# A change to a kernel

A Trainium2 kernel in raw Bass. Each change is traced through the code before it is run; then its result is given, and at the end why.

## The inputs

From the reference program:

~~~python
D_MODEL = 1024
BATCH = 1
SEQ = 256
DEPTH = 2
GRID_W = 64
CTX_LEN = 256
EPS = 1e-6
HEAD_DIM = 64
ATT_HEADS = D_MODEL // 128
ATT_KV_HEADS = ATT_HEADS // 4
ATT_GROUP = ATT_HEADS // ATT_KV_HEADS
WINDOW = 128
BLOCK = 128
ROPE_THETA = 10000.0
ATT_W = ATT_HEADS * HEAD_DIM
KV_W = ATT_KV_HEADS * HEAD_DIM
GLA_HEADS = D_MODEL // 256
GLA_DK = 64
GLA_DV = 64
GLA_LOWRANK = 16
GLA_TAU = 16.0
GLA_CHUNK = 64
GLA_KW = GLA_HEADS * GLA_DK
GLA_VW = GLA_HEADS * GLA_DV
CONV_CH = D_MODEL // 4
CONV_K = 3
MIX_W = ATT_W + GLA_VW + CONV_CH
IN_SIZES = (ATT_W, KV_W, KV_W, GLA_KW, GLA_KW, GLA_VW, GLA_VW, GLA_VW, GLA_LOWRANK, GLA_LOWRANK, CONV_CH, CONV_CH, CONV_CH)
IN_W = ATT_W + 2 * KV_W + 2 * GLA_KW + 3 * GLA_VW + 2 * GLA_LOWRANK + 3 * CONV_CH
D_FF = ((8 * D_MODEL // 3 + 127) // 128) * 128
N_EXPERTS = 8
TOP_K = 2
D_FF_EXPERT = D_FF // 2
N_DENSE = (DEPTH + 1) // 2
N_MOE = DEPTH // 2
kernel_name = 'hybrid_parallel_heads_dit_block'
F32 = jnp.float32
def setup_inputs(seed: int = 0) -> dict:
    key = jax.random.key(seed)
    ks = jax.random.split(key, 24)
    D = D_MODEL
    nrm = lambda k, shape, s: jax.random.normal(k, shape, F32) * s
    return {
        'x': nrm(ks[0], (BATCH, SEQ, D), 1.0),
        'c': nrm(ks[1], (BATCH, D), 1.0),
        'ctx': nrm(ks[2], (BATCH, CTX_LEN, D), 1.0),
        'c_ctx': nrm(ks[3], (D,), 1.0),
        'w_mod': nrm(ks[4], (DEPTH, D, 6 * D), 0.5 * D ** -0.5),
        'b_mod': nrm(ks[5], (DEPTH, 6 * D), 0.02),
        'norm1_g': 1.0 + nrm(ks[6], (DEPTH, D), 0.05),
        'norm2_g': 1.0 + nrm(ks[7], (DEPTH, D), 0.05),
        'w_in': nrm(ks[8], (DEPTH, D, IN_W), D ** -0.5),
        'w_out': nrm(ks[9], (DEPTH, MIX_W, D), MIX_W ** -0.5),
        'attn_sink': nrm(ks[10], (DEPTH, ATT_HEADS), 0.5),
        'gla_w2_f': nrm(ks[11], (DEPTH, GLA_LOWRANK, GLA_KW), GLA_LOWRANK ** -0.5),
        'gla_b_f': nrm(ks[12], (DEPTH, GLA_KW), 0.5),
        'gla_w2_b': nrm(ks[13], (DEPTH, GLA_LOWRANK, GLA_KW), GLA_LOWRANK ** -0.5),
        'gla_b_b': nrm(ks[14], (DEPTH, GLA_KW), 0.5),
        'gla_norm_g': 1.0 + nrm(ks[15], (DEPTH, GLA_DV), 0.05),
        'conv_w': nrm(ks[16], (DEPTH, CONV_K, CONV_CH), CONV_K ** -0.5),
        'ffn_w_gu': nrm(ks[17], (N_DENSE, D, 2 * D_FF), D ** -0.5),
        'ffn_w_down': nrm(ks[18], (N_DENSE, D_FF, D), D_FF ** -0.5),
        'router_w': nrm(ks[19], (N_MOE, D, N_EXPERTS), D ** -0.5),
        'expert_w_gu': nrm(ks[20], (N_MOE, N_EXPERTS, D, 2 * D_FF_EXPERT), D ** -0.5),
        'expert_w_down': nrm(ks[21], (N_MOE, N_EXPERTS, D_FF_EXPERT, D), D_FF_EXPERT ** -0.5),
        'final_norm_g': 1.0 + nrm(ks[22], (D,), 0.05),
    }
def setup_inputs(seed=0):
    import zlib
    import numpy as np
    out = dict(_drawn_inputs(seed))
    spreads = {}
    factors = {'attn_sink': 27.296, 'gla_norm_g': 3.801}
    for name, (base, spread) in spreads.items():
        noise = np.random.default_rng([zlib.crc32(name.encode()), seed]).standard_normal(out[name].shape)
        drawn = base * np.exp(spread * noise) if base else spread * noise
        out[name] = __import__('jax').numpy.asarray(drawn.astype(out[name].dtype))
    for name, factor in factors.items():
        out[name] = (out[name] * factor).astype(out[name].dtype)
    return out
~~~

## The kernel

This version passes the check below. Parts that the changes do not touch are left out, as marked.

~~~python
from contextlib import ExitStack
import numpy as np
import concourse.bass as bass
from concourse import mybir
F32 = mybir.dt.float32
F32R = mybir.dt.float32r
I32 = mybir.dt.int32
U32 = mybir.dt.uint32
ALU = mybir.AluOpType
ACT = mybir.ActivationFunctionType
AX = mybir.AxisListType
P = 128
D = 1024
KT = D // P
CTX, LAT = 256, 256
T = CTX + LAT
# ... lines 17 to 19 left out
HEADS, HD = 8, 64
AT = HEADS * HD // P
CH = 64
# ... lines 23 to 27 left out
NE = 8
MODT = 6 * D // P
# ... lines 30 to 37 left out
def build(nc, d, out):
    ctx = ExitStack()
    with ctx:
        def sb(name, shape, dt=F32, stack=ctx):
            return stack.enter_context(nc.sbuf_tensor(name, shape, dt))
# ... lines 43 to 45 left out
        xT = sb("xT", [P, KT, T])
        ident = sb("ident", [P, P])
# ... lines 48 to 54 left out
        iota = sb("iota", [P, NE])
# ... lines 56 to 67 left out
        router = sb("router", [P, KT, NE])
        mod = sb("mod", [P, LAYERS, 2 * MODT])
# ... lines 70 to 83 left out
        logits = sb("logits", [P, 2, NE])
        top = sb("top", [P, 2, 8])
        topi = sb("topi", [P, 2, 8], U32)
# ... lines 87 to 92 stand in the diff
        region.close()
        gtt = sb("gtt", [P, 2, GT, T])
        gqp = sb("gqp", [P, 2, GT, T])
# ... lines 96 to 98 left out
        region = ExitStack()
# ... lines 100 to 102 left out
        region.close()
        region = ExitStack()
        htm = sb("htm", [P, 2, D], F32, region)
# ... lines 106 to 128 stand in the diff
        lk = sb("lk", [P, GT, T], F32, region)
        lq = sb("lq", [P, GT, T], F32, region)
# ... lines 131 to 134 left out
        cx = sb("cx", [P, 2, 2, LAT + 2], F32, region)
# ... lines 136 to 145 left out
        region = ExitStack()
        outT = sb("outT", [P, KT, LAT], F32, region)
# ... lines 148 to 155 left out
        ps = ctx.enter_context(nc.psum_tensor("ps", [P, 8, 512], F32))
        def sem(name):
            return ctx.enter_context(nc.semaphore(name))
# ... lines 159 to 205 left out
        mixlo = sems("mixlo", LAYERS)
# ... lines 207 to 219 left out
        alo_ready = sems("alo_ready", LAYERS)
# ... lines 221 to 231 left out
        moe_const = sem("moe_const")
        sel_ready = sem("sel_ready")
        pos_done = sem("pos_done")
        passes_ready = sem("passes_ready")
        htm_done = sem("htm_done")
        htm_out = sem("htm_out")
        pair_ready = sem("pair_ready")
# ... lines 239 to 251 stand in the diff
        act_order = sem("act_order")
        dve_order = sem("dve_order")
        def pairs(n0, n1):
            return [("mod", n // (MODT // 2), n % (MODT // 2) * 2 + h) for n in range(n0, n1) for h in range(2)]
# ... lines 256 to 274 left out
        weights0 = [p for p, unit in enumerate(stream0) if unit[0] != "mod"]
# ... lines 276 to 318 left out
        def _(sp):
# ... lines 320 to 347 left out
            sp.wait_ge(passes_ready, 1)
# ... lines 349 to 400 left out
        def att_tiles(l):
            return [2, 3] if l else [2, 3, 0, 1]
# ... lines 403 to 409 left out
        def _(pe):
# ... lines 411 to 503 left out
            def gla(l):
                reads = list(gla_reads(l))
                n_u = n_at = n_o = 0
                for dr in range(2):
# ... lines 508 to 524 left out
                    for step, t in enumerate(gla_tiles(dr)):
# ... lines 526 to 529 left out
                        for c in range(2):
                            for h in range(4):
                                p, hh = h // 2, h % 2
                                mm = nc.tensor.matmul(
# ... lines 534 to 543 left out
                        for p in range(GT):
                            mm = nc.tensor.matmul(ps[:, n_at % 2, 2 * p * P:2 * (p + 1) * P],
# ... lines 546 to 564 left out
                        for ci, c in enumerate(gla_chunks(dr)):
                            for h in range(4):
                                p, hh = h // 2, h % 2
                                o0 = h * P + hh * CH
                                mm = nc.tensor.matmul(
# ... lines 570 to 573 left out
                        mm.then_inc(o_done[l], 1)
                        n_o += 1
                pe.wait_ge(o_out[l], n_o)
                for j in range(AT + 1):
                    src = aq[:, j, CTX:T] if j < AT else ak[:, CTX:T]
                    mm = nc.tensor.matmul(ps[:, j // 2, (j % 2) * LAT:(j % 2) * LAT + LAT], rot[:, :], src,
                                          start=True, stop=True)
                mm.then_inc(rot_done[l], 1)
# ... lines 582 to 585 left out
                for f in range(GT):
                    for n, t in enumerate(reads):
                        mm = nc.tensor.transpose(ps[:, 4 + f, t * P:(t + 1) * P],
                                                 gb[:, n // 2, (n % 2) * 256 + f * P:(n % 2) * 256 + (f + 1) * P],
                                                 ident[:, :])
                    mm.then_inc(yT_done[l], 1)
            def attention(l):
# ... lines 593 to 604 left out
                def turn(i):
                    if i == 1:
                        pe.wait_ge(mixlo[l], GT)
# ... lines 608 to 610 left out
                    for k in range(keys(i)):
                        mm = nc.tensor.transpose(ps[:, 3 + i % 2, k * P:(k + 1) * P],
                                                 prob[:, i % 3, k * P:(k + 1) * P], ident[:, :])
                    mm.then_inc(pT_done[l], 1)
                def pv(i):
                    n, h = i // HEADS, i % HEADS
                    pe.wait_ge(pT_out[l], i + 1)
                    if h == 0 and n >= 2:
                        pe.wait_ge(alo_ready[l], n - 1)
                    kv = CH * (h % 2)
                    for k in range(keys(i)):
                        mm = nc.tensor.matmul(ps[kv:kv + HD, 5 + n % 2, h // 2 * P:(h // 2 + 1) * P],
                                              vt[:, k, kv:kv + HD], probT[:, i % 2, k * P:(k + 1) * P],
                                              start=(k == 0), stop=(k == keys(i) - 1))
                    mm.then_inc(pv_done[l], 1)
# ... lines 626 to 636 left out
            def out_projection(l):
# ... lines 638 to 640 left out
                pe.wait_ge(mixlo[l], 4)
                pe.wait_ge(p_ready[l], HEADS * n_att)
                def attended(k):
                    if k < AT:
                        pe.wait_ge(alo_ready[l], n_att)
# ... lines 646 to 656 left out
            def ffn(l, v0, blocks):
                c0 = q_col(l)
                with pe.Fori(0, blocks) as i:
# ... lines 660 to 669 left out
                    for m in range(KT):
# ... lines 671 to 674 left out
                        if m >= 2:
                            pe.wait_ge(down_out[l], i * KT + m)
# ... lines 677 to 701 stand in the diff
                    pe.wait_ge(flo_ready[1], i * FJ + (j - 1))
# ... lines 703 to 708 stand in the diff
                with pe.Fori(0, n_pass) as i:
                    pe.wait_ge(hs_ready, i + 1)
                    for j in range(FJ):
                        for half in range(2):
# ... lines 713 to 716 left out
                            for kk in range(4):
# ... lines 718 to 720 left out
                                nc.tensor.matmul(o, hs_hi[:, k, :], wl, start=False, stop=False)
                                mm = nc.tensor.matmul(o, hs_lo[:, k, :], wh, start=False, stop=(k == KT - 1))
# ... lines 723 to 735 stand in the diff
                        s = v % H
                        for j, c, n, w in pieces[u]:
# ... lines 738 to 743 left out
                            mm = nc.tensor.matmul(o, elo[:, j, :], whi[:, s, w:w + n], start=False,
                                                  stop=(j == FJ - 1), skip_group_check=True)
                        mm.then_inc(split_used, 1)
# ... lines 747 to 756 stand in the diff
                    norm_sum(0, 2 * n - 4)
                    norm_sum(0, 2 * n - 3)
# ... lines 759 to 771 left out
            for k in range(KT):
                pe.wait_ge(hlo_done, KT * 3 + k + 1)
                for part in (hhi, hlo):
                    mm = nc.tensor.matmul(ps[0:NE, 7, 0:LAT], router[:, k, :], part[:, k, CTX:T].bitcast(F32),
                                          start=(k == 0 and part is hhi), stop=(k == KT - 1 and part is hlo))
            mm.then_inc(lgT_done, 1)
            for t in range(2):
                for k in range(KT):
                    for part in (hhi, hlo):
                        mm = nc.tensor.matmul(ps[:, 2 * t + k // 4, (k % 4) * P:(k % 4 + 1) * P],
                                              part[:, k, CTX + t * P:CTX + (t + 1) * P].bitcast(F32), ident[:, :],
                                              start=(part is hhi), stop=(part is hlo))
                mm.then_inc(htm_done, 1)
                if t == 0:
                    pe.wait_ge(lgT_out, 1)
                    for n in range(2):
                        mm = nc.tensor.transpose(ps[:, 7, n * NE:(n + 1) * NE], lgT[:, n * P:(n + 1) * P],
                                                 ident[0:NE, 0:NE])
                    mm.then_inc(lg_done, 1)
            pe.wait_ge(sel_ready, 1)
            pe.wait_ge(moe_const, 32)
# ... lines 793 to 798 left out
            pe.wait_ge(htm_out, 2)
# ... lines 800 to 803 left out
        def _(act):
            done = [0]
            def then(ins):
                done[0] += 1
                ins.then_inc(act_order, 1)
                act.wait_ge(act_order, done[0])
            act.dma_start(c_raw[:, :], d["c"]).then_inc(c_in, 16)
            act.dma_start(ident[:, :], d["ident"]).then_inc(ident_in, 16)
            act.dma_start(xT[:, :, :], d["x"]).then_inc(x_in, 16)
            def hi(v):
                split_hi(act, v, cols_of(v))
            def mod_rows(n):
                if n % 2:
# ... lines 817 to 820 left out
                    nc.scalar.activation(modrow[:, g % 2, :], ps[:, 7, :], ACT.Copy).then_inc(modrow_out, 1)
            def norm_squares(n, k):
# ... lines 823 to 826 left out
                nc.scalar.activation(sq[:, k % 2, c0:T], xT[:, k, c0:T], ACT.Square).then_inc(sq_ready, 1)
# ... lines 828 to 832 left out
            def norm_hi(n):
                c0 = first_col(n)
                for k in range(KT):
                    act.wait_ge(hf_ready, KT * n + k + 1)
                    nc.scalar.activation(hhi[:, k, c0:T], hf[:, k % 2, c0:T], ACT.Copy).then_inc(hhi_done, 1)
# ... lines 838 to 899 left out
            def gla(l):
                reads = list(gla_reads(l))
                n_o = 0
                for dr in range(2):
# ... lines 904 to 906 left out
                    for p in range(GT):
# ... lines 908 to 910 left out
                        for c in range(2):
                            rows = slice(c * CH, (c + 1) * CH)
                            ins = nc.scalar.activation(gkt[rows, :, c, p * P:(p + 1) * P],
                                                       ps[rows, 4 * dr + p, :].rearrange("p (t n) -> p t n", t=NTT),
                                                       ACT.Copy)
                        ins.then_inc(kt_out[l], 1)
# ... lines 917 to 919 left out
                    for step, t in enumerate(gla_tiles(dr)):
                        if l == 0:
                            mod_rows(PAIR_GLA + NTT * dr + step)
                        if t in reads:
                            act.wait_ge(o_done[l], n_o + 1)
                            nc.scalar.activation(
                                go[:, t, 256 * dr:256 * dr + 256].rearrange("p (g b n) -> p g b n", b=2, n=CH),
                                ps[:, 2 + n_o % 2, :].rearrange("p (g b n) -> p g b n", g=2, n=CH)[:, :, ::3, :],
                                ACT.Copy).then_inc(o_out[l], 1)
# ... lines 929 to 946 left out
            def attention(l):
# ... lines 948 to 957 left out
                for i in range(n_items + 4):
# ... lines 959 to 970 left out
                    if 2 <= i < n_items + 2:
# ... lines 972 to 975 left out
                        nc.scalar.activation(probT[:, j % 2, 0:keys(j) * P], ps[:, 3 + j % 2, 0:keys(j) * P],
                                             ACT.Copy).then_inc(pT_out[l], 1)
# ... lines 978 to 988 left out
            def ffn(l, v0, blocks):
                c0 = q_col(l)
                with act.Fori(0, blocks) as i:
                    for r in range(BLOCK):
# ... lines 993 to 999 left out
                        if r < 2 * FJ and r % 2 == 1:
                            act.wait_ge(fh_ready[l], i * FJ + (j + 1))
                            nc.scalar.activation(fhi[:, j, c0:T], hf[:, j % 2, c0:T], ACT.Copy
# ... lines 1003 to 1006 left out
            def slots_hi(i):
                act.wait_ge(gather_done, i + 1)
                nc.scalar.activation(hs_hi[:, :, :].rearrange("p k n -> p (k n)"),
                                     ps[:, 6:8, :].rearrange("p b n -> p (b n)"), ACT.Copy).then_inc(hs_half, 1)
            def act_hi(i, j):
                act.wait_ge(aT_done, i * FJ + (j + 1))
# ... lines 1013 to 1020 stand in the diff
                with act.Fori(0, n_pass) as i:
                    for r in range(BLOCK):
                        j = r // 2
                        if r < 2 * FJ and r % 2 == 1:
                            act.wait_ge(split_used, i * BLOCK + (v0 + r + 1))
                            if j >= 2:
                                act.wait_ge(fh_ready[1], i * FJ + (j - 1))
                            nc.scalar.activation(esg[:, j % 2, :], ps[:, j % 2, 0:P], ACT.Silu
                                                 ).then_inc(sg_ready[1], 1)
# ... lines 1030 to 1045 stand in the diff
            act.wait_ge(init_done, 1)
            for n in range(START_PAIRS):
                mod_rows(n)
# ... lines 1049 to 1067 left out
            act.wait_ge(mixlo[1], 4)
            act.wait_ge(alo_ready[1], len(att_tiles(1)))
            for dst, name in ((slots, "slots"), (before, "before")):
                act.dma_start(dst[:], d[name]).then_inc(moe_const, 16)
            out_projection(1)
            act.wait_ge(lgT_done, 1)
            nc.scalar.activation(lgT[:, :], ps[0:NE, 7, 0:LAT], ACT.Copy).then_inc(lgT_out, 1)
            for t in range(2):
# ... lines 1076 to 1081 stand in the diff
            for k in range(KT):
                norm_squares(4, k)
            norm_scale(4)
        @block.gpsimd
        def _(pool):
# ... lines 1087 to 1092 left out
            def ffn(l, blocks):
                c0 = q_col(l)
                with pool.Fori(0, blocks) as i:
                    for j in range(FJ):
# ... lines 1097 to 1102 stand in the diff
                    rows = slice(CH * (1 - n), CH * (2 - n))
                    for buf in (gqp[rows, n, :, :], gqb[rows, n, :, :], gkt[rows, :, n, :]):
                        ins = nc.gpsimd.memset(buf, 0.0)
                ins.then_inc(zeroed[l], 1)
                pool.wait_ge(y_ready[l], 1)
                for n in range(2):
                    ins = nc.gpsimd.memset(akz[CH * (1 - n):CH * (2 - n), n, :], 0.0)
                ins.then_inc(zeroed[l], 1)
            for name, dst in CONSTS(locals_=dict(
                    rot=rot, cos=cos, sin=sin, amask=amask, gmask=gmask, reset=reset, iota=iota, b_mod=b_mod,
# ... lines 1113 to 1115 left out
            norm_lo(0)
            zeros(0)
            norm_lo(1)
# ... lines 1119 to 1125 stand in the diff
            done = [0]
            def then(ins):
                done[0] += 1
                ins.then_inc(dve_order, 1)
                dve.wait_ge(dve_order, done[0])
# ... lines 1131 to 1133 left out
            def mods_in(n):
                for g in range(taken[0], n):
                    l, m = g // (MODT // 4), g % (MODT // 4)
                    dve.wait_ge(modT_done, g + 1)
                    then(V.tensor_reduce(modsum[:, g % 2, :].rearrange("p (m j) -> p m j", j=2),
                                         ps[:, MOD_BANK(g), :].rearrange("p (m s n) -> p m n s", m=4, s=4
                                                                         )[:, :, 0:2, :], AX.X, ALU.add))
                    V.tensor_tensor(mod[:, l, 8 * m:8 * m + 8], modsum[:, g % 2, :], b_mod[:, l, 8 * m:8 * m + 8],
                                    ALU.add).then_inc(mod_out, 1)
# ... lines 1143 to 1146 left out
            def make_gain(l, which):
                m0 = 2 * (KT + 3 * KT * which)
                then(V.scalar_tensor_tensor(gain[:, l, which, :], mod[:, l, m0:m0 + 2 * KT], 1.0,
                                            norm_g[:, l, which, :], ALU.add, ALU.mult))
            def kinds_of(c0):
                return [(0, 0, CTX), (1, CTX, T)] if c0 == 0 else [(1, CTX, T)]
            def norm_apply(n):
# ... lines 1154 to 1156 left out
                for k in range(KT):
# ... lines 1158 to 1160 left out
                    for kind, a, b in kinds_of(c0):
                        sh = 2 * (3 * KT * which + k) + kind
                        ins = V.tensor_scalar(hf[:, k % 2, a:b], xn[:, k % 2, a:b],
                                              gain[:, l, which, 2 * k + kind:2 * k + kind + 1],
                                              mod[:, l, sh:sh + 1], ALU.mult, ALU.add)
                        if kind == 1:
                            ins.then_inc(hf_ready, 1)
            def projection(l):
                c0 = q_col(l)
                for n, (kind, _l, f) in enumerate(PROJ_STAGE[l]):
# ... lines 1171 to 1175 left out
                    if kind == "fm" and SX <= f < AQ:
# ... lines 1177 to 1182 left out
                        V.tensor_tensor(cx[:, g, s0:2, 1:LAT + 1],
                                        ps[:, f % 2, c0:T].rearrange("p (s n) -> p s n", n=LAT),
                                        s_c[:, g, c0:T].rearrange("p (s n) -> p s n", n=LAT),
                                        ALU.mult).then_inc(cx_out[l], 1)
# ... lines 1187 to 1203 left out
            def logits_min(l, dr):
                for p in range(GT):
                    dve.wait_ge(abs_done[l], 2 * dr + p + 1)
                    ins = V.tensor_scalar(gt2[dr][:, p, :], ps[:, 2 + 2 * dr + p, :], gla_b[:, l, dr, p:p + 1], 0.0,
                                          ALU.add, ALU.min)
                    if p == GT - 1 and dr:
                        ins.then_inc(z_out[l], 1)
# ... lines 1211 to 1238 left out
            def queries(l, dr, dst):
                c0 = q_col(l)
                for n in range(2):
                    rows = slice(CH * n, CH * (n + 1))
                    ins = V.scalar_tensor_tensor(dst[rows, n, :, c0:T], gt1[dr][rows, :, c0:T], HD ** -0.5,
# ... lines 1244 to 1267 left out
            def gla(l):
# ... lines 1269 to 1271 left out
                for dr in range(2):
# ... lines 1273 to 1283 left out
                    for step, t in enumerate(gla_tiles(dr)):
# ... lines 1285 to 1295 left out
                        for ci, c in enumerate(gla_chunks(dr)):
                            for p in range(GT):
                                col = p * NCH + 2 * t + c
                                ins = V.scalar_tensor_tensor(
# ... lines 1300 to 1323 left out
                V.tensor_tensor(yv, o4[:, :, 0:256], o4[:, :, 256:512], ALU.add).then_inc(y_ready[l], 1)
            def attention(l):
# ... lines 1326 to 1339 left out
                for kv in range(2):
                    rows = slice(kv * HD, (kv + 1) * HD)
                    V.tensor_tensor(akz[rows, kv, CTX:T], rt1[rows, 0:LAT], rt2[rows, 0:LAT], ALU.add)
                    ins = V.tensor_copy(akz[rows, kv, 0:CTX], ak[rows, 0:CTX])
                ins.then_inc(akz_ready[l], 1)
                c0 = q_col(l)
                for f in range(GT):
                    dve.wait_ge(mixhi[l], f + 1)
                    V.scalar_tensor_tensor(hlo[:, AT + f, c0:T], ps[:, 4 + f, c0:T], gla_g[:, l:l + 1],
                                           hhi[:, AT + f, c0:T].bitcast(F32), ALU.mult, ALU.subtract
                                           ).then_inc(mixlo[l], 1)
                for f in range(2):
                    dve.wait_ge(mixhi[l], GT + f + 1)
                    V.tensor_tensor(hlo[:, AT + GT + f, c0:T], s_b[:, f, c0:T],
                                    hhi[:, AT + GT + f, c0:T].bitcast(F32), ALU.subtract).then_inc(mixlo[l], 1)
                def keys(i):
                    return 4 if tiles[i // HEADS] >= 2 else 2
                def tail(n):
                    dve.wait_ge(ahi_ready[l], n + 1)
                    t = tiles[n]
                    V.tensor_tensor(hlo[:, 0:AT, t * P:(t + 1) * P],
                                    ps[:, 5 + n % 2, :].rearrange("p (j n) -> p j n", j=AT),
                                    hhi[:, 0:AT, t * P:(t + 1) * P].bitcast(F32), ALU.subtract
                                    ).then_inc(alo_ready[l], 1)
                for i in range(n_items + 4):
                    if i >= 11 and i % 8 == 3:
                        tail((i - 11) // 8)
                    if i < n_items:
# ... lines 1368 to 1373 left out
                        V.tensor_scalar(negm[:, i:i + 1], mx[:, i:i + 1], -(HD ** -0.5), negsink[:, l, h:h + 1],
                                        ALU.mult, ALU.min).then_inc(negm_ready[l], 1)
                    if 1 <= i <= n_items:
# ... lines 1377 to 1380 left out
                        V.tensor_scalar(prob[:, j % 3, 0:keys(j) * P], prob[:, j % 3, 0:keys(j) * P],
                                        rden[:, j:j + 1], None, ALU.mult).then_inc(pn_ready[l], 1)
                    if l == 0 and 1 <= i <= n_items and i % 2 == 0:
                        mod_step(PAIR_ATT + i // 2 - 1)
            def out_projection(l):
# ... lines 1386 to 1393 left out
                for m in range(KT):
                    dve.wait_ge(split_used, v0 + m + 1)
                    for kind, a, b in kinds_of(c0):
                        g = 2 * (2 * KT + m) + kind
                        ins = V.scalar_tensor_tensor(xT[:, m, a:b], ps[:, m % 2, a:b], mod[:, l, g:g + 1],
                                                     xT[:, m, a:b], ALU.mult, ALU.add)
                        if kind == 1:
                            ins.then_inc(x_mixed[l], 1)
                    lo(v0 + m + H)
                norm_apply(2 * l + 1)
            def ffn(l, v0, blocks):
                c0 = q_col(l)
                dve.sem_inc(down_out[l], 1)
                with dve.Fori(0, blocks) as i:
                    for r in range(BLOCK):
                        if r < 2 * FJ and r % 2 == 1:
# ... lines 1410 to 1414 left out
                            V.tensor_tensor(hf[:, j % 2, c0:T], ps[:, 2 + j % 2, c0:T], sg[:, j % 2, c0:T],
                                            ALU.mult).then_inc(fh_ready[l], 1)
                        if r >= 2 * FJ:
                            m = r - 2 * FJ
                            dve.wait_ge(split_used, i * BLOCK + (v0 + r + 1))
                            for kind, a, b in kinds_of(c0):
                                g = 2 * (5 * KT + m) + kind
                                ins = V.scalar_tensor_tensor(xT[:, m, a:b], ps[:, 4 + m % 2, a:b],
                                                             mod[:, l, g:g + 1], xT[:, m, a:b],
                                                             ALU.mult, ALU.add)
                            ins.then_inc(down_out[l], 1)
# ... lines 1426 to 1431 stand in the diff
                                          ALU.is_equal)
                ins.then_inc(pair_ready, 1)
# ... lines 1434 to 1438 left out
                                ).then_inc(hs_ready, 1)
            def act_lo(i, j):
# ... lines 1441 to 1455 stand in the diff
                        j = r // 2
                        if r < 2 * FJ and r % 2 == 1:
                            dve.wait_ge(sg_ready[1], i * FJ + (j + 1))
                            if j >= 2:
                                dve.wait_ge(aT_done, i * FJ + (j - 1))
                            V.tensor_tensor(eact[:, j % 2, :], esg[:, j % 2, :], ps[:, j % 2, P:2 * P], ALU.mult
                                            ).then_inc(fh_ready[1], 1)
# ... lines 1463 to 1483 stand in the diff
            dve.wait_ge(const_in, 16 * N_CONST)
            then(V.tensor_scalar(negsink[:, :, :], sink[:, :, :], -1.0, None, ALU.mult))
# ... lines 1486 to 1500 left out
            norm_apply(2)
            projection(1)
# ... lines 1503 to 1511 stand in the diff
            for t in range(2):
                then(V.max(top[:, t, :], logits[:, t, :]))
                then(V.max_index(topi[:, t, :], top[:, t, :], logits[:, t, :]))
            then(V.tensor_copy(topf[:, :, :], topi[:, :, :]))
            V.tensor_tensor(gate2[:, :, 0:1], top[:, :, 1:2], top[:, :, 0:1], ALU.subtract).then_inc(topd_ready, 1)
            for t in range(2):
                then(V.tensor_scalar(sel0[:, t, :], iota[:, :], topf[:, t, 0:1], None, ALU.is_equal))
                then(V.tensor_scalar(sel[:, t, :], iota[:, :], topf[:, t, 1:2], None, ALU.is_equal))
            V.tensor_tensor(sel[:, :, :], sel[:, :, :], sel0[:, :, :], ALU.add).then_inc(sel_ready, 1)
            dve.wait_ge(sel_ready, 1)
            dve.wait_ge(tope_ready, 1)
            then(V.tensor_scalar(gate2[:, :, 2:3], gate2[:, :, 1:2], 1.0, None, ALU.add))
            then(V.reciprocal(gate2[:, :, 2:3], gate2[:, :, 2:3]))
# ... lines 1525 to 1541 stand in the diff
                then(V.tensor_scalar(posx[:, :, b * NE:(b + 1) * NE], sel0[:, :, :], -1.0 - P * b, None, ALU.add))
# ... lines 1543 to 1550 stand in the diff
                V.tensor_scalar(outT[:, k, :], xn[:, k % 2, CTX:T], final_g[:, k:k + 1], None,
                                ALU.mult).then_inc(out_ready, 1)
CONST_NAMES = ["b_mod", "norm_g", "sink", "rot", "cos", "sin", "amask", "gmask", "reset", "iota", "final_g",
# ... lines 1554 to 1557 left out
def _constants():
# ... lines 1559 to 1568 left out
    tok = np.arange(LAT)
    ang = np.concatenate([(tok // 64).astype(f32)[:, None] * inv, (tok % 64).astype(f32)[:, None] * inv], 1)
# ... lines 1571 to 1576 left out
    reset = np.broadcast_to((np.arange(T) % CH != 0).astype(f32), (P, T))
    return dict(slots=np.broadcast_to(np.arange(P, dtype=f32), (P, P)), before=(s < t).astype(f32),
                ident=np.eye(P, dtype=f32), rot=rot, cos=np.cos(ang), sin=np.sin(ang), amask=amask, gmask=gmask,
# ... lines 1580 to 1583 left out
def _layout(a):
# ... lines 1585 to 1596 left out
    pair = [h for j in range(AT) for h in (j, AT + j)]
# ... lines 1598 to 1647 left out
~~~

## The check

Each version is built for the chip and then run in the instruction-level simulator with its race detector on. The run must end, and the outputs must be finite and agree with the reference within bounds. A version can fail by a data race, a semaphore race, a deadlock, NaN or inf, wrong values, a read of memory that it has not written, or a refusal by the build. The simulator fills memory that was never written with NaN and refuses most reads of bytes that still belong to an earlier tile.

## Change 1, to the kernel above

~~~diff
--- before.py
+++ after.py
@@ -87,6 +87,8 @@
         topf = sb("topf", [P, 2, 8])
         gate2 = sb("gate2", [P, 2, 4])
         pick = sb("pick", [P, 2, 2, NE])
+        h_rows = nc.dram_tensor("h_rows", (2 * P, D), F32).ap()
+        y_rows = nc.dram_tensor("y_rows", (2 * NE * P, D), F32).ap()
         region = ExitStack()
         hhi = sb("hhi", [P, KT, T], F32R, region)
         hlo = sb("hlo", [P, KT, T], F32R, region)
@@ -106,23 +108,26 @@
         hs_hi = sb("hs_hi", [P, KT, P], F32R, region)
         hs_lo = sb("hs_lo", [P, KT, P], F32R, region)
         pair_in = sb("pair_in", [P, 2, P], F32, region)
-        pair_w = sb("pair_w", [P, 2, P], F32, region)
-        scat = sb("scat", [P, LAT], F32, region)
+        xg = sb("xg", [P, D], F32, region)
+        tok = sb("tok", [P, 2], F32, region)
+        slot_tok = sb("slot_tok", [P, 1], U32, region)
+        slot_at = sb("slot_at", [P, 2, 2], U32, region)
+        slot_f = sb("slot_f", [P, 4, 2, 2], F32, region)
+        wdiag = sb("wdiag", [P, 2, 2, P], F32, region)
+        back = sb("back", [P, 2, 2, D], F32, region)
         esg = sb("esg", [P, 2, P], F32, region)
         eact = sb("eact", [P, 2, P], F32, region)
         ehi = sb("ehi", [P, FJ, P], F32R, region)
         elo = sb("elo", [P, FJ, P], F32R, region)
         ys = sb("ys", [P, D], F32, region)
-        yacc = sb("yacc", [P, KT, LAT], F32, region)
         slots = sb("slots", [P, P], F32, region)
         before = sb("before", [P, P], F32, region)
         lgT = sb("lgT", [NE, LAT], F32, region)
         sel = sb("sel", [P, 2, NE], F32, region)
         sel0 = sb("sel0", [P, 2, NE], F32, region)
         posx = sb("posx", [P, 2, 2 * NE + 1], F32, region)
-        pickx = sb("pickx", [P, 2, 2 * NE], F32, region)
         count = sb("count", [P, 4], F32, region)
-        passes = sb("passes", [P, 2], I32, region)
+        passes = sb("passes", [P, 4], I32, region)
         region.close()
         region = ExitStack()
         la = sb("la", [CH, T], F32, region)
@@ -239,13 +244,20 @@
         gather_done = sem("gather_done")
         hs_half = sem("hs_half")
         hs_ready = sem("hs_ready")
-        pairw_ready = sem("pairw_ready")
-        scat_done = sem("scat_done")
-        scat_out = sem("scat_out")
+        tok_ready = sem("tok_ready")
+        tok_done = sem("tok_done")
+        slot_ready = sem("slot_ready")
+        zero_ready = sem("zero_ready")
+        y_zeroed = sem("y_zeroed")
+        rows_out = sem("rows_out")
+        xg_in = sem("xg_in")
+        ys_used = sem("ys_used")
+        at_ready = sem("at_ready")
+        back_in = sem("back_in")
+        diag_ready = sem("diag_ready")
         aT_done = sem("aT_done")
         ys_ready = sem("ys_ready")
-        sc_done = sem("sc_done")
-        y_added = sem("y_added")
+        sum_done = sem("sum_done")
         x_last = sem("x_last")
         out_ready = sem("out_ready")
         stored = sem("stored")
@@ -677,25 +689,28 @@
                         fm_tile(v, ps[:, 4 + m % 2, c0:T], lambda k: fhi[:, k, c0:T], lambda k: flo[:, k, c0:T],
                                 FJ, ready=(lambda k: pe.wait_ge(flo_ready[l], i * FJ + (k + 1))) if m == 0 else None
                                 ).then_inc(split_used, 1)
+            def slot_tokens(i):
+                pe.wait_ge(pair_ready, i + 1)
+                for t in range(2):
+                    mm = nc.tensor.matmul(ps[:, 6, 0:1], pair_in[:, t, :], tok[:, t:t + 1],
+                                          start=(t == 0), stop=(t == 1))
+                mm.then_inc(tok_done, 1)
             def gather(i):
-                pe.wait_ge(pair_ready, i + 1)
+                pe.wait_ge(xg_in, i * 16 + 16)
+                for k in range(KT):
+                    mm = nc.tensor.transpose(ps[:, 6 + k // 4, (k % 4) * P:(k % 4 + 1) * P],
+                                             xg[:, k * P:(k + 1) * P], ident[:, :])
+                mm.then_inc(gather_done, 1)
+            def rows_back():
+                pe.wait_ge(diag_ready, 4)
+                pe.wait_ge(back_in, 64)
                 for k in range(KT):
                     for t in range(2):
-                        mm = nc.tensor.matmul(ps[:, 6 + k // 4, (k % 4) * P:(k % 4 + 1) * P],
-                                              htm[:, t, k * P:(k + 1) * P], pair_in[:, t, :],
-                                              start=(t == 0), stop=(t == 1))
-                mm.then_inc(gather_done, 1)
-            def scatter(i, n):
-                if n == 0:
-                    pe.wait_ge(ys_ready, i + 1)
-                    pe.wait_ge(scat_out, i + 1)
-                if n >= 2:
-                    pe.wait_ge(y_added, i * 4 + (n - 1))
-                for f in range(2):
-                    mm = nc.tensor.matmul(ps[:, 6 + n % 2, f * LAT:(f + 1) * LAT],
-                                          ys[:, (2 * n + f) * P:(2 * n + f + 1) * P], scat[:, :],
-                                          start=True, stop=True)
-                mm.then_inc(sc_done, 1)
+                        for w in range(2):
+                            mm = nc.tensor.matmul(
+                                ps[:, k // 2, (k % 2) * LAT + t * P:(k % 2) * LAT + (t + 1) * P],
+                                back[:, t, w, k * P:(k + 1) * P], wdiag[:, t, w, :], start=(w == 0), stop=(w == 1))
+                    mm.then_inc(sum_done, 1)
             def turn_act(i, j):
                 pe.wait_ge(fh_ready[1], i * FJ + (j + 1))
                 if j >= 2:
@@ -703,6 +718,8 @@
                 nc.tensor.transpose(ps[:, 2 + j % 2, 0:P], eact[:, j % 2, :], ident[:, :]).then_inc(aT_done, 1)
             def experts():
                 v0 = V_FFN[1]
+                pe.wait_ge(tok_ready, 2)
+                slot_tokens(0)
                 gather(0)
                 pe.wait_ge(passes_ready, 1)
                 n_pass = pe.value_load(passes[0:1, 0:1], min_val=NE, max_val=2 * NE)
@@ -723,13 +740,8 @@
                             mm.then_inc(split_used, 1)
                         if j:
                             turn_act(i, j - 1)
-                        if 1 <= j <= 4:
-                            scatter(i, j - 1)
-                        if j == 6:
-                            pe.wait_ge(pairw_ready, i + 1)
-                            for t in range(2):
-                                mm = nc.tensor.transpose(ps[:, 6, t * P:(t + 1) * P], pair_w[:, t, :], ident[:, :])
-                            mm.then_inc(scat_done, 1)
+                        if j == 3:
+                            slot_tokens(i + 1)
                     for u in range(KT):
                         v = v0 + 2 * FJ + u
                         pe.wait_ge(lo_ready, i * BLOCK + (v + 1))
@@ -747,10 +759,8 @@
                         if u == 0:
                             turn_act(i, FJ - 1)
                         if u == 1:
-                            pe.wait_ge(scat_out, i + 2)
                             gather(i + 1)
-                for n in range(4):
-                    scatter(n_pass, n)
+                rows_back()
             for n in range(START_PAIRS):
                 mod_pair(n)
                 if 2 <= n < 2 + KT // 2:
@@ -1013,8 +1023,8 @@
                 nc.scalar.activation(ehi[:, j, :], ps[:, 2 + j % 2, 0:P], ACT.Copy).then_inc(fhi_ready[1], 1)
             def experts():
                 v0 = V_FFN[1]
-                act.sem_inc(ys_ready, 1)
-                act.sem_inc(scat_out, 1)
+                act.wait_ge(y_zeroed, 16)
+                act.sem_inc(ys_used, 16)
                 slots_hi(0)
                 act.wait_ge(passes_ready, 1)
                 n_pass = act.value_load(passes[0:1, 0:1], min_val=NE, max_val=2 * NE)
@@ -1030,16 +1040,16 @@
                             if j:
                                 act_hi(i, j - 1)
                         split_hi(act, v0 + r + H, DUNIT if 2 * FJ <= r + H < BLOCK else UNIT, i)
-                        if r == 13:
-                            act.wait_ge(scat_done, i + 1)
-                            nc.scalar.activation(scat[:, :], ps[:, 6, 0:LAT], ACT.Copy).then_inc(scat_out, 1)
                         if r == 2 * FJ:
                             act_hi(i, FJ - 1)
                         if r == 2 * FJ + 1:
                             slots_hi(i + 1)
                     act.wait_ge(split_used, i * BLOCK + (v0 + BLOCK))
+                    act.wait_ge(ys_used, i * 16 + 16)
                     nc.scalar.activation(ys[:, :], ps[:, 4:6, :].rearrange("p b n -> p (b n)"), ACT.Copy
                                          ).then_inc(ys_ready, 1)
+                    act.wait_ge(ys_ready, i + 1)
+                    act.dma_start(y_rows[bass.ds(i * P, P), :], ys[:, :]).then_inc(ys_used, 16)
             act.wait_ge(c_in, 16)
             nc.scalar.activation(c_act[:, :, :], c_raw[:, :].rearrange("p (k j) -> p k j", j=2), ACT.Silu
                                  ).then_inc(c_done, 1)
@@ -1076,6 +1086,8 @@
                 act.wait_ge(htm_done, t + 1)
                 nc.scalar.activation(htm[:, t, :], ps[:, 2 * t:2 * t + 2, :].rearrange("p b n -> p (b n)"), ACT.Copy
                                      ).then_inc(htm_out, 1)
+                act.wait_ge(htm_out, t + 1)
+                act.dma_start(h_rows[t * P:(t + 1) * P, :], htm[:, t, :]).then_inc(rows_out, 16)
             act.wait_ge(topd_ready, 1)
             nc.scalar.activation(gate2[:, :, 1:2], gate2[:, :, 0:1], ACT.Exp).then_inc(tope_ready, 1)
             experts()
@@ -1097,6 +1109,25 @@
                         pool.wait_ge(fhi_ready[l], i * FJ + (j + 1))
                         nc.gpsimd.tensor_tensor(flo[:, j, c0:T], hf[:, j % 2, c0:T], fhi[:, j, c0:T].bitcast(F32),
                                                 ALU.subtract).then_inc(flo_ready[l], 1)
+            def experts():
+                with_rows = bass.IndirectOffsetOnAxis(slot_tok[:, 0:1], 0)
+                def fetch(count):
+                    pool.wait_ge(rows_out, 32)
+                    pool.wait_ge(slot_ready, count)
+                    nc.gpsimd.indirect_dma_start(xg[:, :], None, h_rows[:, :], with_rows).then_inc(xg_in, 16)
+                fetch(1)
+                pool.wait_ge(passes_ready, 1)
+                n_end = pool.value_load(passes[0:1, 2:3], min_val=NE + 2, max_val=2 * NE + 2)
+                n_stored = pool.value_load(passes[0:1, 3:4], min_val=16 * (NE + 1), max_val=16 * (2 * NE + 1))
+                with pool.Fori(2, n_end) as n:
+                    fetch(n)
+                pool.wait_ge(at_ready, 1)
+                pool.wait_ge(ys_used, n_stored)
+                for t in range(2):
+                    for w in range(2):
+                        nc.gpsimd.indirect_dma_start(back[:, t, w, :], None, y_rows[:, :],
+                                                     bass.IndirectOffsetOnAxis(slot_at[:, t, w:w + 1], 0)
+                                                     ).then_inc(back_in, 16)
             def zeros(l):
                 projected(pool, l)
                 for n in range(2):
@@ -1119,7 +1150,14 @@
             ffn(0, 2)
             norm_lo(2)
             zeros(1)
+            pool.wait_ge(mixlo[1], 4)
+            pool.wait_ge(alo_ready[1], len(att_tiles(1)))
+            nc.gpsimd.memset(back[:, 0, 0, :], 0.0).then_inc(zero_ready, 1)
+            pool.wait_ge(zero_ready, 1)
+            nc.gpsimd.dma_start(y_rows[NE * P:2 * NE * P, :].rearrange("(p a) n -> p a n", p=P),
+                                back[:, 0, 0:1, :].broadcast_to([P, NE, D])).then_inc(y_zeroed, 16)
             norm_lo(3)
+            experts()
         @block.vector
         def _(dve):
             V = nc.vector
@@ -1426,6 +1464,22 @@
                         b = v0 + r + H
                         cols = DUNIT if 2 * FJ <= r + H < BLOCK else UNIT
                         split_lo(dve, b, cols, i)
+            def rows_of_tokens():
+                f = slot_f
+                then(V.tensor_tensor(pick[:, :, :, :], pick[:, :, :, :],
+                                     sel0[:, :, :].rearrange("p t (o e) -> p t o e", o=1
+                                                             ).broadcast_to([P, 2, 2, NE]), ALU.mult))
+                then(V.tensor_reduce(f[:, 0, :, :], pick[:, :, :, :], AX.X, ALU.add))
+                then(V.tensor_scalar(f[:, 1, :, :], f[:, 0, :, :], P + 0.5, float((NE - 1) * P),
+                                     ALU.is_gt, ALU.mult))
+                then(V.scalar_tensor_tensor(f[:, 2, :, :], topf[:, :, 0:2], float(P), f[:, 0, :, :],
+                                            ALU.mult, ALU.add))
+                then(V.scalar_tensor_tensor(f[:, 3, :, :], f[:, 2, :, :], -1.0, f[:, 1, :, :], ALU.add, ALU.add))
+                V.tensor_copy(slot_at[:, :, :], f[:, 3, :, :]).then_inc(at_ready, 1)
+                for t in range(2):
+                    for w in range(2):
+                        V.tensor_scalar(wdiag[:, t, w, :], ident[:, :], gate2[:, t, 2 + w:3 + w], None, ALU.mult
+                                        ).then_inc(diag_ready, 1)
             def pair(i):
                 for t in range(2):
                     ins = V.tensor_scalar(pair_in[:, t, :], slots[:, :], posx[:, t, bass.ds(i, 1)], None,
@@ -1441,15 +1495,16 @@
                 dve.wait_ge(fhi_ready[1], i * FJ + (j + 1))
                 V.tensor_tensor(elo[:, j, :], ps[:, 2 + j % 2, 0:P], ehi[:, j, :].bitcast(F32), ALU.subtract
                                 ).then_inc(flo_ready[1], 1)
-            def add(i, n):
-                dve.wait_ge(sc_done, i * 4 + (n + 1))
-                y = yacc[:, 2 * n:2 * n + 2, :].rearrange("p f n -> p (f n)")
-                V.tensor_tensor(y, y, ps[:, 6 + n % 2, :], ALU.add).then_inc(y_added, 1)
+            def slots_of(i):
+                dve.wait_ge(tok_done, i + 1)
+                V.tensor_copy(slot_tok[:, 0:1], ps[:, 6, 0:1]).then_inc(slot_ready, 1)
             def experts():
                 v0 = V_FFN[1]
                 dve.wait_ge(moe_const, 32)
                 pair(0)
+                slots_of(0)
                 slots_lo(0)
+                rows_of_tokens()
                 n_pass = dve.value_load(passes[0:1, 0:1], min_val=NE, max_val=2 * NE)
                 with dve.Fori(0, n_pass) as i:
                     for r in range(BLOCK):
@@ -1463,21 +1518,14 @@
                             if j:
                                 act_lo(i, j - 1)
                         split_lo(dve, v0 + r + H, DUNIT if 2 * FJ <= r + H < BLOCK else UNIT, i)
-                        if r in (3, 5, 7, 9):
-                            add(i, (r - 3) // 2)
+                        if r == 3:
+                            pair(i + 1)
                         if r == 9:
-                            for t in range(2):
-                                ins = V.tensor_scalar(pair_w[:, t, :], slots[:, :], posx[:, t, bass.ds(i, 1)],
-                                                      pickx[:, t, bass.ds(i, 1)], ALU.is_equal, ALU.mult)
-                            ins.then_inc(pairw_ready, 1)
-                            pair(i + 1)
+                            slots_of(i + 1)
                         if r == 2 * FJ:
                             act_lo(i, FJ - 1)
                         if r == 2 * FJ + 1:
                             slots_lo(i + 1)
-                for n in range(4):
-                    add(n_pass, n)
-                dve.wait_ge(y_added, n_pass * 4 + 4)
             then(V.memset(ps[:, 7, :], 0.0))
             then(V.memset(ones[:, :], 1.0))
             V.memset(epsc[:, :], EPS).then_inc(init_done, 1)
@@ -1503,9 +1551,11 @@
             gla(1)
             attention(1)
             out_projection(1)
-            then(V.memset(yacc[:, :, :], 0.0))
-            then(V.memset(ys[:, :], 0.0))
-            then(V.memset(scat[:, :], 0.0))
+            dve.wait_ge(moe_const, 32)
+            then(V.tensor_reduce(slot_f[:, 0, 0, 0:1], before[:, :], AX.X, ALU.add))
+            for t in range(2):
+                V.tensor_scalar(tok[:, t:t + 1], slot_f[:, 0, 0, 0:1], -1.0, float(P - 1 + t * P), ALU.mult, ALU.add
+                                ).then_inc(tok_ready, 1)
             then(V.memset(posx[:, :, :], -1.0))
             dve.wait_ge(lg_done, 1)
             then(V.tensor_copy(logits[:, :, :], ps[:, 7, 0:2 * NE].rearrange("p (t e) -> p t e", t=2)))
@@ -1525,17 +1575,15 @@
             then(V.tensor_tensor(gate2[:, :, 3:4], gate2[:, :, 1:2], gate2[:, :, 2:3], ALU.mult))
             for t in range(2):
                 for w in range(2):
-                    then(V.tensor_scalar(pick[:, t, w, :], iota[:, :], topf[:, t, w:w + 1],
-                                         gate2[:, t, 2 + w:3 + w], ALU.is_equal, ALU.mult))
-                for b in range(2):
-                    then(V.tensor_tensor(pickx[:, t, b * NE:(b + 1) * NE], pick[:, t, 0, :], pick[:, t, 1, :],
-                                         ALU.add))
+                    then(V.tensor_scalar(pick[:, t, w, :], iota[:, :], topf[:, t, w:w + 1], None, ALU.is_equal))
             dve.wait_ge(pos_done, 1)
             then(V.tensor_reduce(count[:, 0:1], ps[:, 6, 2 * NE:3 * NE], AX.X, ALU.max))
             then(V.tensor_scalar(count[:, 1:2], count[:, 0:1], P + 0.5, 1.0, ALU.is_gt, ALU.add))
             then(V.tensor_scalar(count[:, 2:3], count[:, 1:2], float(NE), None, ALU.mult))
             then(V.tensor_copy(passes[:, 0:1], count[:, 2:3]))
-            V.tensor_copy(passes[:, 1:2], count[:, 1:2]).then_inc(passes_ready, 1)
+            then(V.tensor_copy(passes[:, 1:2], count[:, 1:2]))
+            then(V.tensor_scalar(passes[:, 2:3], count[:, 2:3], 2.0, None, ALU.add))
+            V.tensor_scalar(passes[:, 3:4], count[:, 2:3], 16.0, 16.0, ALU.mult, ALU.add).then_inc(passes_ready, 1)
             then(V.scalar_tensor_tensor(sel0[:, :, :], ps[:, 6, 0:2 * NE].rearrange("p (t e) -> p t e", t=2), 1.0,
                                         sel[:, :, :], ALU.add, ALU.mult))
             for b in range(2):
@@ -1543,8 +1591,9 @@
             experts()
             for m in range(KT):
                 g = 2 * (5 * KT + m) + 1
-                V.scalar_tensor_tensor(xT[:, m, CTX:T], yacc[:, m, :], mod[:, 1, g:g + 1], xT[:, m, CTX:T],
-                                       ALU.mult, ALU.add).then_inc(x_last, 1)
+                dve.wait_ge(sum_done, m + 1)
+                V.scalar_tensor_tensor(xT[:, m, CTX:T], ps[:, m // 2, (m % 2) * LAT:(m % 2 + 1) * LAT],
+                                       mod[:, 1, g:g + 1], xT[:, m, CTX:T], ALU.mult, ALU.add).then_inc(x_last, 1)
             dve.wait_ge(rs_ready, 4 + 1)
             for k in range(KT):
                 then(V.tensor_tensor(xn[:, k % 2, CTX:T], xT[:, k, CTX:T], rs[:, CTX:T], ALU.mult))
~~~

### Trace

1. Hunks in order.
   - Names: DRAM `h_rows` (256 rows) and `y_rows` (2048 rows) are added. In the region, `pair_w`, `scat`, `yacc`, `pickx` go, and `xg`, `tok`, `slot_tok`, `slot_at`, `slot_f`, `wdiag`, `back` come. `passes` gets 4 columns.
   - Semaphores: the scatter set goes; tok, slot, zero, rows, xg, ys, at, back, diag and sum semaphores come.
   - PE: `slot_tokens` (bank 6 column 0), a transposing `gather` (banks 6, 7), `rows_back` (banks 0 to 3); scatter and its waits go.
   - ACT: waits for `y_zeroed`, stores `ys` per pass, stores `htm`.
   - Pool: indirect fetches and final row reads; zeroing of the upper half of `y_rows`.
   - DVE: `rows_of_tokens`, `slots_of`, `pair` moved to r == 3, `tok`, two more counts, and a final sum from PSUM.

2. Space: the region loses 1024+1024+8192+128 = 10368 bytes and gains about 22.1 KiB (`back` 16384, `xg` 4096, `wdiag` 2048, small ones). Growth is about 12 KiB. The total cannot be formed, because most allocations are left out.

3. Token numbers: `before` holds s < t, so its row sum on partition s is 127-s. `-1.0, float(P - 1 + t * P)` gives s + 128t, as intended. `dve.wait_ge(moe_const, 32)` precedes the read, and `then` orders sum before use. PE waits `tok_ready, 2`. An empty slot sums to token 0, a valid row whose result nobody selects.

4. Could `slot_tokens(0)` overwrite the ranks in bank 6? DVE reads them into `count` and `sel0` before `pair(0)`, and PE waits `pair_ready, i + 1`. The token column is then read by `slots_of`, whose `slot_ready` gates Pool's fetch, and `gather` waits `xg_in`. The bank-6 exchange is ordered by that chain.

5. Loop reuse. Pass 0: PE waits `hs_ready, 1`, so both readers of banks 6 and 7 are done. At j == 3 it waits `pair_ready, 2` and writes bank 6; DVE at r == 9 waits `tok_done, 2`; Pool at n = 2 waits `slot_ready, 2`; PE at u == 1 waits `xg_in, 32`. Rewriting `pair_in` at r == 3 follows the earlier `tok_done` wait. Could fetch 2 overwrite `xg` under gather 0? `tok_done` 2 comes from a matmul after gather 0, and matmuls complete in program order. That also covers `slot_tok`, since gather 0 waited for its fetch. A middle pass i = 4 repeats this: pair 6, token 6, fetch 6, `xg_in` 96. With 8 passes, the last asks for pair 9, and Pool's n runs 2 to 9, so nine fetches meet nine gathers. With 16, `posx` column 16 exists and is -1.

6. `ys_used`: ACT gives 16 itself, then one DMA per pass gives 16. Pass 0 waits 16, pass 1 waits 32, with one store in flight, so no other increment can satisfy a wait. `n_stored` is 16·8+16 = 144 or 16·16+16 = 272, inside the declared bounds. Rows 1024 to 2047 are zeroed first, and ACT waits `y_zeroed, 16`. `h_rows`: ACT waits `htm_out` before each store and Pool waits `rows_out, 32`, the full count of both. `ys_ready` separates the activation from its store.

7. Row addresses: `sel0` holds rank plus one. The index is 128e + position - 1, plus 896 when the position exceeds 128.5. For expert e, position 129, that is 128e + 1024, row 0 of pass 8+e; `posx` for b = 1 gives slot 0. The two agree. `pick` without gates is a one-hot; the gates move to `wdiag`, from columns 2 and 3 of `gate2`, both followed by `then`.

8. `back`: Pool clears it after `mixlo[1]` 4 and the last `alo_ready[1]`, and waits `zero_ready` before the DMA. Later reads into `back` follow `ys_used`, hence `y_zeroed`, so the zero source is no longer read. The bytes' earlier tenants are partly unseen. ACT loads `slots` and `before` into the same region under the same two waits. Pool's early wait needs nothing from its later `norm_lo(3)`, so no cycle appears.

9. `rows_back` entry: does anyone still use banks 0 to 3? PE waits `back_in, 64`, which follows ACT's last store. DVE's last read of banks 0/1 is followed by `fh_ready`, which `turn_act` waits for; its last read of banks 2/3 gives `flo_ready`, whose wait in the down stage is left out. Entry looks ordered.

10. `rows_back` body: `ps[:, k // 2, (k % 2) * LAT + t * P:...]`, then `mm.then_inc(sum_done, 1)` once per k. Two values of k share a bank: k = 0 writes bank 0 columns 0:256, k = 1 writes bank 0 columns 256:512. DVE does `dve.wait_ge(sum_done, m + 1)` and reads `ps[:, m // 2, ...]`. At m = 0 it is released by k = 0 and reads bank 0. Is PE held before k = 1? Both of its waits stand ahead of the loop; no wait inside asks about DVE. So the four matmuls of k = 1 write bank 0 on all 128 partitions while DVE reads bank 0 on all 128. The same holds for k = 2/3 in bank 1, and on through bank 3.

11. Do disjoint columns excuse it? The Trainium skill's PSUM page says a TensorE write and a VectorE read in one bank and quadrant collide even at disjoint columns; the hardware does not arbitrate and raises `PSUM_COLLISION`. The rule is to guard by bank and quadrant. The removed scatter kept it: both halves of a bank were written before `sc_done`, and PE waited `y_added` before reusing the bank. Those waits left with the hunk.

12. Does timing avoid it? PE runs straight from k = 0 into k = 1, just as the first DVE read is released. No printed line separates them, and on any schedule the ordering is absent. Values read would be complete columns, so a value test alone might not show it.

13. Remaining operands: `scalar_tensor_tensor` takes one PSUM tensor and one SBUF tensor, which is legal. Indirect DMAs are issued by Pool and touch only SBUF and DRAM. The transposes are float32 into float32 PSUM.

14. Weighing: the passes, counts and addresses close. The fault is in the final sum: even m reads a bank that PE is still writing for odd k. It is met after the expert loop. Region space and earlier tenants are only unknowns. The forecast is a PSUM bank conflict between PE and DVE in banks 0 to 3.

Verdict before the run: it fails with a data race (chance of passing: 17 in 100).

### Result

The version failed with a data race.

~~~text
PsumBankConflict: PSUM bank conflict (core 0): DVE READ(ps) and the earlier PE WRITE(ps) both use PSUM bank 0, partitions 0-31, and nothing orders them: the earlier instruction is PE instruction #7143 and engine DVE is only synchronized with PE instructions through #7139.
Prior Instruction I-5832 :  PE Matmult out=[dt.float32@ps_set+384:[[4096, 128], [1, 128]]] in=[dt.float32@wdiag_set+384:[[512, 128], [1, 128]], dt.float32@back_set+3200:[[4096, 128], [1, 128]]] start_tensor_calc=False stop_tensor_calc=True tile_size=(128, 128) tile_position=(0, 0)  update:S[sum_done]++1
Current Instruction I-9583 : DVE TensorScalarPtr wait:S[sum_done]>=1 out=[dt.float32@xT_set+256:[[4096, 128], [1, 256]]] in=[dt.float32@ps_set:[[4096, 128], [1, 256]], dt.float32@mod_set+177:[[192, 128], [1, 1]], dt.float32@xT_set+256:[[4096, 128], [1, 256]]] op0=AluOpType.mult reverse0=False op1=AluOpType.add reverse1=False apply_transpose=False is_tensor_scalar_addr=False is_scalar_tensor_tensor=True is_tensor_tensor_scan=False negate_second_output=False  update:S[x_last]++1
~~~

## Trying a fix

Step 10 found this. The prior write is k = 1, t = 1, w = 1 (`ps` offset 384, `back` offset 3200). The current read is m = 0, released by `sum_done` at 1, which covers PE only through #7139. The wait must count both halves of a bank.

~~~diff
--- before.py
+++ after.py
@@ -1592,5 +1592,5 @@
             for m in range(KT):
                 g = 2 * (5 * KT + m) + 1
-                dve.wait_ge(sum_done, m + 1)
+                dve.wait_ge(sum_done, m // 2 * 2 + 2)
                 V.scalar_tensor_tensor(xT[:, m, CTX:T], ps[:, m // 2, (m % 2) * LAT:(m % 2 + 1) * LAT],
                                        mod[:, 1, g:g + 1], xT[:, m, CTX:T], ALU.mult, ALU.add).then_inc(x_last, 1)
~~~

The waits become 2, 2, 4, 4, 6, 6, 8, 8. Each read of bank m // 2 then follows both k that write it, and PE never returns to that bank inside `rows_back`. The eight increments reach the last count, so no deadlock appears. The final values, the down stage's wait for the last reads of banks 2 and 3, and the left-out final norm have yet to be shown by a run. They look sound, so a pass is likely. Chance of passing: 86 in 100.

The patched version passed the check.

The pass confirms that the changed `sum_done` wait ends the bank conflict in the simulator; it does not prove the order on a chip, where the patched version was not run. The patch cures the fault: only the overlap of an even `m`'s read with the next `k`'s writes to its bank goes, and every part of the change stays. Signalling once per bank in `rows_back` would serve too, with the wait recounted.

## Why change 1 failed

The rule is the Trainium skill's PSUM page: TensorE writing while VectorE reads one bank and quadrant collides, even on disjoint columns. Before the change, `scatter` signalled `sc_done` after both halves of a bank, and within a pass PE waited `y_added` before reusing it.

A chip could be harmed too: where the two accesses overlap in time, that page reports `PSUM_COLLISION` and mostly wrong data for colliding readers. This kernel on a chip: not run.

The trace in hindsight. The trace's forecast was right. Step 10 decided it, by running `k` = 0 and `k` = 1 through bank 0 against `sum_done, m + 1`; step 11 supplied the rule and correctly recalled that the removed scatter signalled only after both halves of a bank.

One step is false for a chip. Step 12: "Values read would be complete columns". The columns stored are complete, but the Trainium skill says colliding reads mostly return wrong data.

Step 9's "Entry looks ordered" and step 8's earlier tenants rested partly on left-out lines, and step 2's space total was open. The patched version keeps those allocations and that entry and passed, so the simulator and the build accept them; that settles nothing about a chip.

To carry over. When pieces of a result share a PSUM bank and quadrant, check that no two different engines can access that bank and quadrant at the same time, since disjoint columns there still collide. With TensorE writing and another engine reading, either the reader waits for the last TensorE write there, or TensorE waits for the reader before its next write there.
